# A change to a kernel

A Trainium2 kernel in Tile. Each change is traced through the code before it is run; then its result is given, and at the end why.

## The inputs

From the reference program:

~~~python
D_MODEL = 1024
BATCH = 1
SEQ = 256
DEPTH = 2
MEM_LEN = 256
DA_HEADS = 8
DA_HEAD_DIM = 64
DA_V_DIM = 2 * DA_HEAD_DIM
DA_WIDTH = DA_HEADS * DA_V_DIM
QK_WIDTH = DA_HEADS * 2 * DA_HEAD_DIM
LAMBDA_INIT_SCALE = 0.1
CONV_WIDTH = 512
CONV_K = 3
MEM_HEADS = 4
MEM_HEAD_DIM = 128
MEM_WIDTH = MEM_HEADS * MEM_HEAD_DIM
N_BRANCH = 3
ROPE_THETA = 10000.0
Q_BLOCK = 128
N_EXPERTS = 16
N_GROUPS = 4
EXPERTS_PER_GROUP = N_EXPERTS // N_GROUPS
TOP_K = 2
D_FF_EXPERT = 512
EXPERT_BLOCK = 128
LN_EPS = 1e-5
RMS_EPS = 1e-5
DEEPNORM_ALPHA = (2 * DEPTH) ** 0.25
DEEPNORM_BETA = (8 * DEPTH) ** -0.25
IN_SIZES = (QK_WIDTH, QK_WIDTH, DA_WIDTH, CONV_WIDTH, CONV_WIDTH, CONV_WIDTH, MEM_WIDTH, N_BRANCH * D_MODEL)
IN_COLS = sum(IN_SIZES)
IN_SPLITS = tuple(sum(IN_SIZES[:i + 1]) for i in range(len(IN_SIZES) - 1))
kernel_name = 'hybrid_diffattn_shortconv_memxattn_grouped_moe'
~~~

The reference program's inputs, by name, type and shape:

~~~text
x: float32 [1, 256, 1024]
mem: float32 [1, 256, 1024]
positions: int32 [1, 256]
w_in: float32 [2, 1024, 8192]
lambda_q1: float32 [2, 64]
lambda_k1: float32 [2, 64]
lambda_q2: float32 [2, 64]
lambda_k2: float32 [2, 64]
diff_subln_g: float32 [2, 128]
conv_w: float32 [2, 3, 512]
w_mem_kv: float32 [2, 1024, 1024]
w_br_attn: float32 [2, 1024, 1024]
w_br_conv: float32 [2, 512, 1024]
w_br_mem: float32 [2, 512, 1024]
w_out: float32 [2, 1024, 1024]
ln1_g: float32 [2, 1024]
ln1_b: float32 [2, 1024]
ln2_g: float32 [2, 1024]
ln2_b: float32 [2, 1024]
w_router: float32 [1024, 16]
router_bias: float32 [16]
w_exp_gate: float32 [2, 16, 1024, 512]
w_exp_up: float32 [2, 16, 1024, 512]
w_exp_down: float32 [2, 16, 512, 1024]
~~~

## The kernel

This version passes the check below. Parts that the changes do not touch are left out, as marked.

~~~python
import math
from contextlib import ExitStack, nullcontext
import numpy as np
import concourse.bass as bass
import concourse.tile as tile
from concourse import mybir
from concourse.bass import ds
from concourse._compat import with_exitstack
F32 = mybir.dt.float32
F32R = mybir.dt.float32r
BF = mybir.dt.bfloat16
I32 = mybir.dt.int32
AF = mybir.ActivationFunctionType
OP = mybir.AluOpType
AX = mybir.AxisListType
PE = mybir.EngineType.PE
D = 1024
S = 256
DEPTH = 2
H = 8
KD = D // 128
E = 16
EG = 4
CAP = 64
FF = 512
ALPHA = (2 * DEPTH) ** 0.25
EPS = 1e-5
NEG = -1.0e30
LAM = [0.8 - 0.6 * math.exp(-0.3 * l) for l in range(DEPTH)]
TWO_PI = 2.0 * math.pi
C1 = 6.28125
C2 = float(np.float32(math.floor((TWO_PI - C1) * 2 ** 20) / 2 ** 20))
C3 = float(np.float32(TWO_PI - C1 - C2))
MAGIC = 12582912.0
REV = (0, 0, 0, 1)
WARM = 20
WARM2 = 0
FILL = 20700
MTE = 14
IFE = 15
MAN = None
PU = 3
PG = 3
PH = 1
PA = 1
PC = 1
PD = 1
NU = 5
BETWEEN = 3
AHEAD = 8
MORE = 3
STEADY = 9
HL_BUFS = 6
S_BUFS = 12
X_BUFS = 3
L_BUFS = 15
@with_exitstack
def trunk(ctx: ExitStack, tc: tile.TileContext, x, mem, positions, w_in, lq1, lk1, lq2, lk2, subln, conv_w,
          w_kv, w_ba, w_bc, w_bm, w_out, ln1_g, ln1_b, ln2_g, ln2_b, w_router, r_bias, w_eg, w_eu, w_ed,
          cst, out):
    nc = tc.nc
    const = ctx.enter_context(tc.tile_pool(name="const", bufs=1))
    sb = ctx.enter_context(tc.tile_pool(name="sb", bufs=1))
    ps = ctx.enter_context(tc.tile_pool(name="ps", bufs=1, space=bass.MemoryType.PSUM))
    ctx.enter_context(tc.manual_schedule(engines={PE}))
    def bank(shape, tag="g", dtype=F32):
        return ps.tile(shape, dtype, name="ps_" + tag, tag=tag, bufs=4)
    def big(shape, dtype, name):
        return sb.tile(shape, dtype, name=name, tag="L", bufs=L_BUFS)
    def small(shape, dtype, name):
        return sb.tile(shape, dtype, name=name, tag="S", bufs=S_BUFS)
    def other(shape, dtype, name):
        return sb.tile(shape, dtype, name=name, tag="X", bufs=X_BUFS)
    def row_bcast(src, n):
        return bass.AP(tensor=src.tensor, offset=src.offset, ap=[[0, 128], [1, n]])
    def ws(w, c0):
        return [((slice(0, 8),), w[:, c0:c0 + 256].rearrange("(k p) n -> p k n", p=128))], (8, 256)
    def mv(w, r0, c0):
        return [((slice(0, 4),), w[r0:r0 + 512, c0:c0 + 512].rearrange("(k p) n -> p k n", p=128))], (4, 512)
    def part(w):
        return [mv(w, 0, 0), mv(w, 512, 0) + (True,)]
    def rows(w, r0):
        return [((slice(0, 2),), w[r0:r0 + 256, :].rearrange("(k p) n -> p k n", p=128))], (2, 1024)
    plan = []
    def plan_mem(l):
        plan.extend([ws(w_kv[l], 0), ws(w_kv[l], 256), mv(w_kv[l], 0, 512), mv(w_kv[l], 512, 512)])
    for l in range(DEPTH):
        wi = w_in[l]
        plan_mem(l)
        for p in range(4):
            plan += [ws(wi, p * 256), ws(wi, 1024 + p * 256)]
            if p % 2 == 0:
                c = 2048 + (p // 2) * 512
                plan += [mv(wi, 0, c), mv(wi, 512, c)]
        plan += [ws(wi, 4608), ws(wi, 4864)]
        for j in range(2):
            plan += [ws(wi, 4096 + j * 256), ws(wi, 3584 + j * 256), ws(wi, 3072 + j * 256)]
        for j in range(4):
            c = j * 256
            plan += [ws(wi, 5120 + i * 1024 + c) for i in range(3)]
            if 0 < j < 3:
                plan.append(rows(w_out[l], c - 256))
            plan.append(ws(w_ba[l], c))
            plan.append(([((slice(0, 4),), w_bc[l][:, c:c + 256].rearrange("(k p) n -> p k n", p=128)),
                          ((slice(4, 8),), w_bm[l][:, c:c + 256].rearrange("(k p) n -> p k n", p=128))],
                         (8, 256)))
        plan += [rows(w_out[l], 512), rows(w_out[l], 768)]
        plan += part(w_eg[l][0])
        for e in range(E):
            if e + 1 < E:
                plan += part(w_eu[l][e]) + part(w_eg[l][e + 1])
            if e + 2 == E:
                plan += part(w_eu[l][e + 1])
            plan += [mv(w_ed[l][e], 0, 0), mv(w_ed[l][e], 0, 512)]
    raws = {}
    state = {"fetched": 0, "taken": 0, "ahead": AHEAD}
    def fetch():
        i = state["fetched"]
        if i >= len(plan):
            return
        state["fetched"] = i + 1
        parts, (a, b) = plan[i][:2]
        t = sb.tile([128, a, b], F32, name="raw", tag="L", bufs=L_BUFS)
        for (sl,), src in parts:
            nc.sync.dma_start(t[:, sl, :], src)
        raws[i] = t
    def ahead(n=None):
        if n is not None:
            state["ahead"] = n
        while state["fetched"] < min(len(plan), state["taken"] + state["ahead"]):
            fetch()
    def after(ins):
        return tc.issue_after(ins.ins) if ins is not None else nullcontext()
    halves, ready = [], []
    def pump(n=1):
        while n > 0:
            if not halves:
                i = state["taken"]
                if i == len(plan):
                    return
                state["taken"] = i + 1
                raw = raws.pop(i)
                a, b = plan[i][1]
                for h in range(2):
                    if (a, b) == (8, 256):
                        halves.append((raw[:, :, h * 128:(h + 1) * 128], [128, 8, 128], False))
                    else:
                        halves.append((raw[:, h * (a // 2):(h + 1) * (a // 2), :], [128, a // 2, b],
                                       h == 1 and len(plan[i]) > 2))
            src, shape, _ = halves.pop(0)
            hi = sb.tile(shape, F32R, name="hi", tag="hi", bufs=HL_BUFS)
            lo = sb.tile(shape, F32R, name="lo", tag="lo", bufs=HL_BUFS)
            with after(state.get("act")):
                nc.scalar.activation(hi, src, AF.Copy)
            with after(state.get("dve")):
                nc.vector.tensor_tensor(lo, src, hi.bitcast(F32), op=OP.subtract)
            ready.append((hi, lo))
            n -= 1
            if halves and halves[0][2]:
                ready.append(halves.pop()[0])
            if not halves:
                ahead()
    def use():
        if not ready:
            pump()
        return ready.pop(0)
    def take():
        return use(), use()
    def split(hi, lo, src, scale=None):
        if scale is None:
            return (nc.scalar.activation(hi, src, AF.Copy),
                    nc.vector.tensor_tensor(lo, src, hi.bitcast(F32), op=OP.subtract))
        nc.scalar.activation(hi, src, AF.Copy, scale=scale)
        nc.vector.scalar_tensor_tensor(lo, src, scale, hi.bitcast(F32), op0=OP.mult, op1=OP.subtract)
    mm = nc.tensor.matmul
    def ws_block(dst, w, act, k0=0, n=8):
        (wh, wl), (ah, al) = w, act
        for k in range(n):
            mm(dst, wh[:, k0 + k, :], ah[:, k, :], start=(k == 0), stop=False)
            mm(dst, wh[:, k0 + k, :], al[:, k, :], start=False, stop=False)
        for k in range(n):
            mm(dst, wl[:, k0 + k, :], ah[:, k, :], start=False, stop=(k == n - 1))
    ones = const.tile([128, 128], F32, name="ones")
    jp = const.tile([128, 128], I32, name="jp")
    nc.gpsimd.iota(jp, pattern=[[1, 128]], base=0, channel_multiplier=-1)
    mts = {}
    def load_mem(l, eng):
        mt = big([128, 2, D], F32, "mt")
        for t in range(2):
            eng.dma_start(mt[:, t, :], mem[0, t * 128:(t + 1) * 128, :])
        mts[l] = mt
    load_mem(0, nc.sync)
    fetch()
    fetch()
    xt = big([128, 2, D], F32, "xt")
    for t in range(2):
        nc.sync.dma_start(xt[:, t, :], x[0, t * 128:(t + 1) * 128, :])
    ahead()
    posi = small([128, S], I32, "posi")
    nc.scalar.dma_start(posi, row_bcast(positions[0], S))
    cc = const.tile([128, 2], F32, name="cc")
    nc.scalar.dma_start(cc, cst)
    prow = small([62, 128], F32, "prow")
    r0 = 0
    for a, n in ((subln, DEPTH), (conv_w.rearrange("l i (b p) -> (l i b) p", p=128), 12 * DEPTH),
                 (ln1_g.rearrange("l (k p) -> (l k) p", p=128), KD * DEPTH),
                 (ln1_b.rearrange("l (k p) -> (l k) p", p=128), KD * DEPTH),
                 (lq1, 1), (lk1, 1), (lq2, 1), (lk2, 1)):
        src = a if n > 1 else bass.AP(tensor=a.tensor, offset=a.offset, ap=[[128, 1], [1, 128]])
        nc.gpsimd.dma_start(prow[r0:r0 + n, :], src)
        r0 += n
    wr_raw = small([128, KD, E], F32, "wr_raw")
    nc.gpsimd.dma_start(wr_raw, w_router.rearrange("(k p) e -> p k e", p=128))
    rb = const.tile([128, E], F32, name="rb")
    nc.gpsimd.dma_start(rb, row_bcast(r_bias, E))
    i64 = const.tile([128, CAP], F32, name="i64")
    nc.gpsimd.iota(i64, pattern=[[1, CAP]], base=1, channel_multiplier=0, allow_small_or_imprecise_dtypes=True)
    dec16 = const.tile([128, E], F32, name="dec16")
    nc.gpsimd.iota(dec16, pattern=[[-1, E]], base=E, channel_multiplier=0, allow_small_or_imprecise_dtypes=True)
    ident = const.tile([128, 128], F32, name="ident")
    nc.vector.tensor_scalar(ident, jp, 0.0, None, op0=OP.is_equal)
    identb = const.tile([128, 128], BF, name="identb")
    nc.vector.tensor_copy(identb, ident)
    before = const.tile([128, 128], BF, name="before")
    nc.vector.tensor_scalar(before, jp, 0.0, None, op0=OP.is_gt)
    cmask = const.tile([128, 128], F32, name="cmask")
    nc.vector.tensor_scalar(cmask, jp, 0.0, NEG, op0=OP.is_gt, op1=OP.mult)
    onesb = const.tile([128, 128], BF, name="onesb")
    nc.vector.memset(onesb, 1.0)
    nc.gpsimd.memset(ones, 1.0)
    mhalf = const.tile([128, 4], F32, name="mhalf")
    nc.gpsimd.memset(mhalf, -0.5)
    cmask2 = cmask[:, None, :].to_broadcast([128, 2, 128])
    def transposed(src):
        th, tl = big([128, KD, S], F32R, "th"), big([128, KD, S], F32R, "tl")
        for k in range(0, KD, 2):
            b = bank([128, 2, S])
            for a in range(2):
                for t in range(2):
                    nc.tensor.transpose(b[:, a, t * 128:(t + 1) * 128],
                                        src[:, t, (k + a) * 128:(k + a + 1) * 128], ident)
            state["last"] = split(th[:, k:k + 2, :], tl[:, k:k + 2, :], b)
        return th, tl
    def gain_shift(g, b):
        gb = big([128, 2, D], F32, "gb")
        nc.gpsimd.dma_start(gb[:, 0, :], row_bcast(g, D))
        nc.gpsimd.dma_start(gb[:, 1, :], row_bcast(b, D))
        return gb
    def rsqrt(v):
        nc.gpsimd.tensor_scalar(v, v, EPS, None, op0=OP.add)
        nc.gpsimd.tensor_tensor(v, v, mhalf[:, 0:1], op=OP.pow)
    def residual(xt, acc, st, t):
        sm = sb.tile([128, 2], F32, name="rsum", bufs=2)
        nm, rstd = st[:, 0, t:t + 1], st[:, 1, t:t + 1]
        for c in range(2):
            v = xt[:, t, c * 512:(c + 1) * 512]
            nc.vector.scalar_tensor_tensor(v, v, ALPHA, acc[c], op0=OP.mult, op1=OP.add, accum_out=sm[:, c:c + 1])
        nc.vector.tensor_scalar(nm, sm[:, 0:1], sm[:, 1:2], -1.0 / D, op0=OP.add, op1=OP.mult)
        sq = small([128, D], BF, "sqx")
        nc.scalar.activation(sq, xt[:, t, :], AF.Square, bias=nm, accum_out=rstd)
        nc.gpsimd.tensor_scalar(rstd, rstd, 1.0 / D, EPS, op0=OP.mult, op1=OP.add)
        nc.gpsimd.tensor_tensor(rstd, rstd, mhalf[:, 0:1], op=OP.pow)
    def normalise(dst, src, st, gb, t, step=D):
        nc.vector.scalar_tensor_tensor(dst[:, t, :], src[:, t, :], st[:, 0, t:t + 1], gb[:, 0, :],
                                       op0=OP.add, op1=OP.mult)
        for c in range(0, D, step):
            v, b = dst[:, t, c:c + step], gb[:, 1, c:c + step]
            nc.vector.scalar_tensor_tensor(v, v, st[:, 1, t:t + 1], b, op0=OP.mult, op1=OP.add)
    kv = {}
    def mem_units(l):
# ... lines 271 to 281 left out
        yield from mv_units(act, vm)
    def mv_units(act, dsts):
        ah, al = act
        b = [bank([128, 512]) for _ in range(2)]
# ... lines 286 to 302 left out
    for _ in range(NU):
# ... lines 304 to 306 left out
    for _ in units:
# ... lines 308 to 313 left out
    for name, quarter in (("sin", 0.0), ("cos", 0.25)):
# ... lines 315 to 329 left out
        tab = const.tile([128, S], F32, name=name)
# ... lines 331 to 338 left out
    def columns():
        b = bank([128, 62])
        nc.tensor.transpose(b, prow, ident[0:62, 0:62])
        pcol = const.tile([128, 62], F32, name="pcol")
        nc.vector.tensor_copy(pcol, b)
        lpr = const.tile([128, 2], F32, name="lpr")
# ... lines 345 to 348 left out
        for l in range(DEPTH):
            wg, wb = const.tile([128, KD, E], F32, name=f"wr{l}"), small([128, KD, E], F32, "wb")
# ... lines 351 to 355 left out
        par["subs"] = const.tile([128, DEPTH], F32, name="subs")
# ... lines 357 to 359 left out
    def sums(lpr, wbs):
        lexp = const.tile([128, 2, DEPTH], F32, name="lexp")
# ... lines 362 to 365 left out
        nlam = par["nlam"] = const.tile([128, DEPTH], F32, name="nlam")
# ... lines 367 to 370 left out
        mm(b, ones, wbs, start=True, stop=True)
        wsum = par["wsum"] = const.tile([128, DEPTH, E], F32, name="wsum")
        nc.scalar.activation(wsum, b[:, 0], AF.Copy)
        bw = par["bw"] = const.tile([128, DEPTH, E], F32, name="bw")
        nc.vector.tensor_tensor(bw, b[:, 1], rb[:, None, :].to_broadcast([128, DEPTH, E]), op=OP.add)
    def proj(l, xT, qk, vt, br, late2):
        def one():
            b = bank([128, 2, S])
            w = take()
            for i in range(2):
                ws_block(b[:, i, :], w[i], xT)
                yield 2600
            return b
# ... lines 384 to 423 left out
    def softmax_parts(b, width, scale, n=2):
        st = sb.tile([128, 3, 2], F32, name="smm", bufs=4)
        nc.vector.tensor_reduce(st[:, 0, :n], b, axis=AX.X, op=OP.max)
        nc.vector.tensor_scalar(st[:, 0, :n], st[:, 0, :n], -scale, None, op0=OP.mult)
        p = small([128, n, width], F32, "p")
        for c in range(n):
            nc.scalar.activation(p[:, c, :], b[:, c, :], AF.Exp, scale=scale, bias=st[:, 0, c:c + 1],
                                 accum_out=st[:, 1, c:c + 1])
        nc.vector.reciprocal(st[:, 2, :n], st[:, 1, :n])
        return p, st[:, 2, :]
    def attention(l, p, qk, vt, yT, fill, values):
# ... lines 435 to 437 left out
        for h in range(2):
            st = sb.tile([128, 3, 2, 2], F32, name="sm", bufs=4)
# ... lines 440 to 487 left out
        ss = sb.tile([128, 2, 2], F32, name="ss", bufs=2)
# ... lines 489 to 536 left out
    def mixers(l, xT, done):
# ... lines 538 to 540 left out
        def late():
            yT.extend([big([128, KD, S], F32R, "yh"), big([128, KD, S], F32R, "yl")])
        def late2():
            if "c" in br:
                return
            ch, cl = big([128, KD, S], F32R, "ch"), big([128, KD, S], F32R, "cl")
            br["c"] = ch[:, 0:4, :], cl[:, 0:4, :]
            br["m"] = ch[:, 4:8, :], cl[:, 4:8, :]
        gen = proj(l, xT, qk, vt, br, late2)
        def fill(ns):
            while ns > 0:
                try:
                    ns -= next(gen)
                except StopIteration:
                    return
        def values(i):
            while (i, "v") not in qk:
                next(gen)
# ... lines 559 to 573 left out
        for _ in gen:
            pass
        acc = None
# ... lines 577 to 631 left out
        return acc
    def turn(xt, t, copies):
        rT = []
        for k in range(0, KD, 4):
# ... lines 636 to 645 left out
    def scores(l, rT, lt, t):
        b = bank([E, 128])
        for k in range(KD):
            mm(b, wr[l][:, k, :], rT[k // 4][:, k % 4, :], start=(k == 0), stop=(k == KD - 1))
        return nc.scalar.activation(lt[:, t * 128:(t + 1) * 128], b, AF.Copy)
    def route(l, lt, st):
        def rt(shape, name, dtype=F32):
            return sb.tile(shape, dtype, name=name)
# ... lines 654 to 664 left out
        T = range(2)
# ... lines 666 to 669 left out
        oh = [rt(sh, f"oh{i}") for i in range(2)]
        def first_of_max(src, i, dst):
            v.tensor_reduce(mx[:, i, :], src, axis=AX.X, op=OP.max)
            for t in T:
                v.scalar_tensor_tensor(key[:, t], src[:, t], col(i, t), dec16, op0=OP.is_equal, op1=OP.mult)
            v.tensor_reduce(mx[:, 2 + i, :], key, axis=AX.X, op=OP.max)
            for t in T:
                v.tensor_scalar(dst[:, t], key[:, t], col(2 + i, t), None, op0=OP.is_equal)
# ... lines 678 to 692 left out
        slot = rt(sh, "slot")
        v.scalar_tensor_tensor(slot, b[:, 0:2, :], 1.0, asb, op0=OP.add, op1=OP.mult)
        warm(WARM2)
        yield slot
        cnti = rt([128, 1], "cnti", I32)
        v.tensor_reduce(cnti, b[:, 2, :], axis=AX.X, op=OP.max)
        g = nc.gpsimd
        w2, w1 = mx[:, 4, :], mx[:, 5, :]
        g.tensor_tensor(w2, mx[:, 1, :], mx[:, 0, :], op=OP.subtract)
        nc.scalar.activation(w2, w2, AF.Exp)
        g.tensor_scalar(w1, w2, 1.0, None, op0=OP.add)
        v.reciprocal(w1, w1)
        g.tensor_tensor(w2, w2, w1, op=OP.mult)
        gx, rem = rt(sh, "gx"), rt(sh, "rem")
        g.tensor_tensor(gw, oh[0], w1[:, :, None].to_broadcast(sh), op=OP.mult)
        g.tensor_tensor(rem, oh[1], w2[:, :, None].to_broadcast(sh), op=OP.mult)
        g.tensor_tensor(gw, gw, rem, op=OP.add)
        gp = rt([128, 2, E, 3], "gp", BF)
        g.tensor_copy(gp[:, :, :, 0], gw)
        g.tensor_tensor(rem, gw, gp[:, :, :, 0], op=OP.subtract)
        g.tensor_copy(gp[:, :, :, 1], rem)
        g.tensor_tensor(rem, rem, gp[:, :, :, 1], op=OP.subtract)
        g.tensor_copy(gp[:, :, :, 2], rem)
        g.tensor_scalar(gx, slot, CAP + 0.5, 1.0 / ALPHA, op0=OP.is_ge, op1=OP.mult)
        g.tensor_tensor(gx, gx, gw, op=OP.mult)
        yield gx, gp, cnti
    def overflow(l, xt, gx):
        xf = big([128, KD, S], F32, "xf")
        for k in range(0, KD, 2):
            b = bank([128, 2, S])
            for a in range(2):
                for t in range(2):
                    nc.tensor.transpose(b[:, a, t * 128:(t + 1) * 128],
                                        xt[:, t, (k + a) * 128:(k + a + 1) * 128], ident)
            nc.vector.tensor_copy(xf[:, k:k + 2, :], b)
        with tc.For_i(0, E, 1) as e:
            pr = []
            for w in (w_eg[l], w_eu[l]):
                b = [bank([128, FF]) for _ in range(2)]
                for k in range(KD):
                    wt = other([128, FF], F32, "wt")
                    nc.sync.dma_start(wt, w[ds(e, 1), k * 128:(k + 1) * 128, :].rearrange("o p n -> p (o n)"))
                    for t in range(2):
                        mm(b[t], xf[:, k, t * 128:(t + 1) * 128], wt, start=(k == 0), stop=(k == KD - 1))
                pr.append(b)
            hs = []
            for t in range(2):
                hx = other([128, FF], F32, "hx")
                nc.scalar.activation(hx, pr[0][t], AF.Silu)
                nc.vector.tensor_mul(hx, pr[1][t], hx)
                hs.append(hx)
            hT = big([128, 4, S], F32, "hTx")
            for t in range(2):
                b = bank([128, 4, 128])
                for f in range(4):
                    nc.tensor.transpose(b[:, f, :], hs[t][:, f * 128:(f + 1) * 128], ident)
                nc.vector.tensor_copy(hT[:, :, t * 128:(t + 1) * 128], b)
            for c in range(2):
                b = [bank([128, 512]) for _ in range(2)]
                for f in range(4):
                    wt = other([128, 512], F32, "wt")
                    nc.sync.dma_start(wt, w_ed[l][ds(e, 1), f * 128:(f + 1) * 128, c * 512:(c + 1) * 512]
                                      .rearrange("o p n -> p (o n)"))
                    for t in range(2):
                        mm(b[t], hT[:, f, t * 128:(t + 1) * 128], wt, start=(f == 0), stop=(f == 3))
                for t in range(2):
                    v = xt[:, t, c * 512:(c + 1) * 512]
                    nc.vector.scalar_tensor_tensor(v, b[t], gx[:, t, ds(e, 1)], v, op0=OP.mult, op1=OP.add)
    def warm(n):
        if n:
            b = bank([128, 4, 128])
            for _ in range(n):
                for i in range(4):
                    mm(b[:, i, :], identb, onesb, start=True, stop=True)
    def moe(l, xt, lt, st, gb):
        routing = route(l, lt, st)
        slot = next(routing)
        xh, xl = big([128, 2, D], F32R, "xh"), big([128, 2, D], F32R, "xl")
        for t in range(2):
            normalise(xt, xt, st, gb, t)
            nc.scalar.activation(xh[:, t, :], xt[:, t, :], AF.Copy)
            nc.vector.tensor_tensor(xl[:, t, :], xt[:, t, :], xh[:, t, :].bitcast(F32), op=OP.subtract)
        PF, XG, CT, GS = {}, {}, {}, {}
        def places(g):
            pf = small([128, 2, EG, CAP], F32R, "pf")
            ins = nc.vector.tensor_tensor(pf, i64[:, None, None, :].to_broadcast([128, 2, EG, CAP]),
                                          slot[:, :, g * EG:(g + 1) * EG, None].to_broadcast([128, 2, EG, CAP]),
                                          op=OP.is_equal)
            if g == 0:
                state["dve"] = ins
            PF[g] = pf
        def gather(g):
            h = [big([128, 4, EG, 2 * CAP], F32R, f"xg{i}") for i in range(2)]
            h.append(small([128, 2, EG, CAP], F32, "xgf"))
            XG[g] = h
            pf = PF[g]
            for k in range(KD):
                yield
                b = bank([128, 2, EG, CAP])
                for i, xs in enumerate((xh, xl)):
                    full = k >= KD - 2
                    for t in range(2):
                        mm(b[:, 0 if full else i], xs[:, t, k * 128:(k + 1) * 128], pf[:, t],
                           start=(t == 0 and not (full and i)), stop=(t == 1 and not (full and not i)))
                if full:
                    src, dst = b[:, 0], h[2][:, k - KD + 2]
                else:
                    src, dst = b, h[k // 4][:, k % 4].rearrange("p e (h s) -> p h e s", h=2)
                nc.scalar.activation(dst, src, AF.Copy)
        def scatter_maps(g):
            pd = small([128, 2 * EG, 2, CAP], BF, "pd")
            nc.scalar.activation(pd, PF[g].bitcast(F32).rearrange("p t e s -> p (t e) s")[:, :, None, :]
                                 .to_broadcast([128, 2 * EG, 2, CAP]), AF.Copy)
            yield
            b = bank([128, EG, 4])
            for e in range(EG):
                for t in range(2):
                    mm(b[:, e, 0:3], pd[:, t * EG + e], gp[:, t, g * EG + e, :], start=(t == 0), stop=(t == 1))
            gs = sb.tile([128, EG], F32, name="gs", bufs=2)
            nc.vector.tensor_reduce(gs, b[:, :, 0:3], axis=AX.X, op=OP.add)
            GS[g] = gs
            CT[g] = [small([128, 2, S], F32R, "ct") for _ in range(2)]
            for e in range(0, EG, 2):
                yield
                b = bank([128, 2, S])
                for i in range(2):
                    for t in range(2):
                        mm(b[:, i, t * 128:(t + 1) * 128], pd[:, t * EG + e + i], identb, start=True, stop=True)
                nc.scalar.activation(CT[g][e // 2], b, AF.Copy)
        def group(g):
            places(g)
            yield from gather(g)
            yield from scatter_maps(g)
            yield
        state["ahead"] = STEADY
        prep = group(0)
        next(prep)
        gx, gp, cnti = next(routing)
        next(routing, None)
        for _ in range(KD):
            next(prep)
        acc = [[bank([128, 512], "acc") for _ in range(2)] for _ in range(2)]
        def up(e, mids=None):
            b = bank([128, FF])
            xg = XG[e // EG]
            def one(n, w):
                for ww in w:
                    for kk in range(2):
                        mm(b, xg[n // 2][:, 2 * (n % 2) + kk, e % EG, :], ww[:, kk, :],
                           start=(n == 0 and kk == 0 and ww is w[0]), stop=(n == 2 and kk == 1 and ww is w[1]))
            one(0, use())
            one(1, use())
            w, plain = use(), use()
            for kk in range(2):
                mm(b[0:CAP], xg[2][:, kk, e % EG, :], plain[:, kk, :], start=False, stop=False)
            if mids:
                mids()
            one(2, w)
            return b
        def copied(b):
            r = small([CAP, FF], F32, "up")
            nc.scalar.activation(r, b[CAP:128], AF.Copy)
            return r
        def total(b, r):
            nc.vector.tensor_tensor(r, b[0:CAP], r, op=OP.add)
            return r
        def gated(e, u, g):
            nc.vector.scalar_tensor_tensor(g, u, GS[e // EG][0:CAP, e % EG:e % EG + 1], g,
                                           op0=OP.mult, op1=OP.mult)
            return g
        def hidden(gate):
            b = bank([128, 4, CAP])
            for f in range(4):
                nc.tensor.transpose(b[:, f, :], gate[:, f * 128:(f + 1) * 128], ident[0:CAP, 0:CAP])
            h = small([128, 4, 2 * CAP], F32R, "hT")
            split(h[:, :, 0:CAP], h[:, :, CAP:], b)
            return h
        def down(h, between):
            ys = []
            for c in range(2):
                b = bank([128, 512])
                for i in range(2):
                    w = use()
                    for ww in w:
                        for kk in range(2):
                            f = 2 * i + kk
                            mm(b, h[:, f, :], ww[:, kk, :], start=(f == 0 and ww is w[0]),
                               stop=(f == 3 and ww is w[1]))
                yh, yl = small([128, 512], F32R, "yh"), small([128, 512], F32R, "yl")
                split(yh, yl, b)
                ys.append((yh, yl))
                if c == 0:
                    between()
            return ys
        def combine(e, ys, cs=(0, 1)):
            ct = CT[e // EG][e % EG // 2]
            for t in range(2):
                for c in cs:
                    for i in range(2):
                        mm(acc[t][c], ct[:, e % 2, t * 128:(t + 1) * 128], ys[c][i],
                           start=(e == 0 and i == 0), stop=(e == E - 1 and i == 1))
        g = up(0)
        g = total(g, copied(g))
        state["act"] = state["dve"] = None
        for _ in prep:
            pass
        nc.scalar.activation(g, g, AF.Silu)
        pump(3)
        ctx2 = tc.manual_schedule(engines=MAN) if MAN else nullcontext()
        with ctx2:
            pend, u = None, None
            for e in range(E):
                if e + 1 < E:
                    u = up(e)
                    pump(PU)
                    u = total(u, copied(u))
                h = gated(e, u, g)
                if e % EG == 0 and e // EG + 1 < E // EG:
                    prep = group(e // EG + 1)
                if e % EG < 3:
                    for _ in range(4):
                        next(prep, None)
                if e == E - 5:
                    xt = big([128, 2, D], F32, "xt")
                    for t in range(2):
                        nc.vector.tensor_tensor(xt[:, t, :], xl[:, t, :].bitcast(F32), xh[:, t, :].bitcast(F32),
                                                op=OP.add)
                if e == E - 4 and l + 1 < DEPTH:
                    load_mem(l + 1, nc.gpsimd)
                if e == MTE and l + 1 < DEPTH:
                    mT[l + 1] = transposed(mts.pop(l + 1))
                hT = []
                if e + 1 < E:
                    def middle():
                        pump(PG)
                        hT.append(hidden(h))
                        pump(PH)
                    gb_ = up(e + 1, middle)
                    r = copied(gb_)
                    pump(PA)
                    g = total(gb_, r)
                    nc.scalar.activation(g, g, AF.Silu)
                else:
                    hT.append(hidden(h))
                if pend is not None:
                    combine(*pend)
                if e + 2 == E:
                    u = up(e + 1)
                    u = total(u, copied(u))
                pump(PC)
                pend = e, down(hT[0], lambda: pump(PD))
                if e == IFE:
                    most = nc.values_load(cnti[0:1, 0:1], min_val=0, max_val=S)
                    with tc.If(most > CAP):
                        overflow(l, xt, gx)
            for c in range(2):
                combine(*pend, (c,))
        return xt, acc
    for l in range(DEPTH):
        gb, rT, st = [], [], sb.tile([128, 2, 2], F32, name="lnst", bufs=2)
        lt = small([E, S], F32, "lt")
        def done(t, acc):
            if t == 0:
                gb.append(gain_shift(ln1_g[l], ln1_b[l]))
            if t == 2:
                rT.append(turn(xt, 0, REV[0:2]))
                return
            residual(xt, acc[t], st, t)
            if t == 1:
                scores(l, rT[0], lt, 0)
                rT.append(turn(xt, 1, REV[2:4]))
                state["act"] = scores(l, rT[1], lt, 1)
        mixers(l, xT, done)
        xt, acc = moe(l, xt, lt, st, gb[0])
        last = l + 1 == DEPTH
        gb, st = gain_shift(ln2_g[l], ln2_b[l]), sb.tile([128, 2, 2], F32, name="lnst", bufs=2)
        for t in range(2):
            residual(xt, acc[t], st, t)
        src, xt = xt, big([128, 2, D], F32, "xt")
        for t in range(2):
            normalise(xt, src, st, gb, t, 512 if last else D)
            if last:
                for c in range(2):
                    sl = slice(c * 512, (c + 1) * 512)
                    (nc.sync, nc.scalar)[c].dma_start(out[0, t * 128:(t + 1) * 128, sl], xt[:, t, sl])
        if not last:
            units = mem_units(l + 1)
            ns = 0
            while ns < FILL:
                ns += next(units)
            xT = transposed(xt)
            for _ in units:
                pass
_INS = ['x', 'mem', 'positions', 'w_in', 'lambda_q1', 'lambda_k1', 'lambda_q2', 'lambda_k2', 'diff_subln_g',
        'conv_w', 'w_mem_kv', 'w_br_attn', 'w_br_conv', 'w_br_mem', 'w_out', 'ln1_g', 'ln1_b', 'ln2_g', 'ln2_b',
        'w_router', 'router_bias', 'w_exp_gate', 'w_exp_up', 'w_exp_down']
def _consts():
    inv = (10000.0 ** (-np.arange(0, 64, 2, dtype=np.float64) / 64)).astype(np.float32)
    sign = np.where((np.arange(128) // 32) % 2 == 0, -1.0, 1.0).astype(np.float32)
    return np.stack([np.tile(inv, 4), sign], axis=1)
def kernel(**inputs):
    import concourse.bacc as bacc
    from concourse.bass_utils import run_bass_kernel_spmd
    nc = bacc.Bacc("TRN2", target_bir_lowering=False, num_devices=1)
    arrays, args = {}, []
    for name in _INS:
        a = np.ascontiguousarray(inputs[name])
        arrays["in_" + name] = a
        args.append(nc.dram_tensor("in_" + name, a.shape, mybir.dt.from_np(a.dtype), kind="ExternalInput").ap())
    arrays["consts"] = _consts()
    args.append(nc.dram_tensor("consts", arrays["consts"].shape, F32, kind="ExternalInput").ap())
    args.append(nc.dram_tensor("out_0", (1, S, D), F32, kind="ExternalOutput").ap())
    with tile.TileContext(nc) as tc:
        trunk(tc, *args)
    r = run_bass_kernel_spmd(nc, [arrays], core_ids=[0])
    return r.results[0]["out_0"]
~~~

## The check

Each version is built for the chip and then run in the instruction-level simulator with its race detector on. The run must end, and the outputs must be finite and agree with the reference within bounds. A version can fail by a data race, a semaphore race, a deadlock, NaN or inf, wrong values, a read of memory that it has not written, or a refusal by the build. The simulator fills memory that was never written with NaN and refuses most reads of bytes that still belong to an earlier tile. Tile gives a tile its slot at its first write; tiles of one tag take their slots in the order in which the code first writes them, while other ready work may be reordered; a deadlock over slots is found when the kernel is built.

## Change 1, to the kernel above

~~~diff
--- before.py
+++ after.py
@@ -36,15 +36,6 @@
 WARM = 20
 WARM2 = 0
 FILL = 20700
-MTE = 14
-IFE = 15
-MAN = None
-PU = 3
-PG = 3
-PH = 1
-PA = 1
-PC = 1
-PD = 1
 NU = 5
 BETWEEN = 3
 AHEAD = 8
@@ -77,8 +68,8 @@
         return [((slice(0, 8),), w[:, c0:c0 + 256].rearrange("(k p) n -> p k n", p=128))], (8, 256)
     def mv(w, r0, c0):
         return [((slice(0, 4),), w[r0:r0 + 512, c0:c0 + 512].rearrange("(k p) n -> p k n", p=128))], (4, 512)
-    def part(w):
-        return [mv(w, 0, 0), mv(w, 512, 0) + (True,)]
+    def proj_tiles(w, p):
+        return [mv(w[2 * p + i], r, 0) for r in (0, 512) for i in range(2)]
     def rows(w, r0):
         return [((slice(0, 2),), w[r0:r0 + 256, :].rearrange("(k p) n -> p k n", p=128))], (2, 1024)
     plan = []
@@ -105,13 +96,13 @@
                           ((slice(4, 8),), w_bm[l][:, c:c + 256].rearrange("(k p) n -> p k n", p=128))],
                          (8, 256)))
         plan += [rows(w_out[l], 512), rows(w_out[l], 768)]
-        plan += part(w_eg[l][0])
-        for e in range(E):
-            if e + 1 < E:
-                plan += part(w_eu[l][e]) + part(w_eg[l][e + 1])
-            if e + 2 == E:
-                plan += part(w_eu[l][e + 1])
-            plan += [mv(w_ed[l][e], 0, 0), mv(w_ed[l][e], 0, 512)]
+        plan += proj_tiles(w_eg[l], 0) + proj_tiles(w_eu[l], 0)
+        for p in range(E // 2):
+            if p + 1 < E // 2:
+                plan += proj_tiles(w_eg[l], p + 1)
+            plan += [mv(w_ed[l][2 * p + i], 0, c) for c in (0, 512) for i in range(2)]
+            if p + 1 < E // 2:
+                plan += proj_tiles(w_eu[l], p + 1)
     raws = {}
     state = {"fetched": 0, "taken": 0, "ahead": AHEAD}
     def fetch():
@@ -143,11 +134,10 @@
                 a, b = plan[i][1]
                 for h in range(2):
                     if (a, b) == (8, 256):
-                        halves.append((raw[:, :, h * 128:(h + 1) * 128], [128, 8, 128], False))
+                        halves.append((raw[:, :, h * 128:(h + 1) * 128], [128, 8, 128]))
                     else:
-                        halves.append((raw[:, h * (a // 2):(h + 1) * (a // 2), :], [128, a // 2, b],
-                                       h == 1 and len(plan[i]) > 2))
-            src, shape, _ = halves.pop(0)
+                        halves.append((raw[:, h * (a // 2):(h + 1) * (a // 2), :], [128, a // 2, b]))
+            src, shape = halves.pop(0)
             hi = sb.tile(shape, F32R, name="hi", tag="hi", bufs=HL_BUFS)
             lo = sb.tile(shape, F32R, name="lo", tag="lo", bufs=HL_BUFS)
             with after(state.get("act")):
@@ -156,10 +146,14 @@
                 nc.vector.tensor_tensor(lo, src, hi.bitcast(F32), op=OP.subtract)
             ready.append((hi, lo))
             n -= 1
-            if halves and halves[0][2]:
-                ready.append(halves.pop()[0])
             if not halves:
                 ahead()
+    def whole():
+        assert not halves and not ready
+        i = state["taken"]
+        state["taken"] = i + 1
+        ahead()
+        return raws.pop(i)
     def use():
         if not ready:
             pump()
@@ -782,43 +776,41 @@
                 state["dve"] = ins
             PF[g] = pf
         def gather(g):
-            h = [big([128, 4, EG, 2 * CAP], F32R, f"xg{i}") for i in range(2)]
-            h.append(small([128, 2, EG, CAP], F32, "xgf"))
-            XG[g] = h
+            xg = XG[g] = big([128, KD, EG * CAP], F32, "xg")
             pf = PF[g]
-            for k in range(KD):
-                yield
-                b = bank([128, 2, EG, CAP])
-                for i, xs in enumerate((xh, xl)):
-                    full = k >= KD - 2
-                    for t in range(2):
-                        mm(b[:, 0 if full else i], xs[:, t, k * 128:(k + 1) * 128], pf[:, t],
-                           start=(t == 0 and not (full and i)), stop=(t == 1 and not (full and not i)))
-                if full:
-                    src, dst = b[:, 0], h[2][:, k - KD + 2]
+            for k in range(0, KD, 2):
+                b = bank([128, 2, EG * CAP])
+                for a in range(2):
+                    yield
+                    for i, xs in enumerate((xh, xl)):
+                        for t in range(2):
+                            mm(b[:, a], xs[:, t, (k + a) * 128:(k + a + 1) * 128], pf[:, t],
+                               start=(i == 0 and t == 0), stop=(i == 1 and t == 1))
+                if k % 4:
+                    nc.vector.tensor_copy(xg[:, k:k + 2], b)
                 else:
-                    src, dst = b, h[k // 4][:, k % 4].rearrange("p e (h s) -> p h e s", h=2)
-                nc.scalar.activation(dst, src, AF.Copy)
+                    nc.scalar.activation(xg[:, k:k + 2], b, AF.Copy)
         def scatter_maps(g):
-            pd = small([128, 2 * EG, 2, CAP], BF, "pd")
-            nc.scalar.activation(pd, PF[g].bitcast(F32).rearrange("p t e s -> p (t e) s")[:, :, None, :]
-                                 .to_broadcast([128, 2 * EG, 2, CAP]), AF.Copy)
+            pd = small([128, 2, 2, 2 * CAP], BF, "pd")
+            nc.scalar.activation(pd, PF[g].bitcast(F32).rearrange("p t (i e) s -> p t i (e s)", i=2), AF.Copy)
             yield
-            b = bank([128, EG, 4])
-            for e in range(EG):
+            b = bank([128, 2, 2, 4])
+            for i in range(2):
                 for t in range(2):
-                    mm(b[:, e, 0:3], pd[:, t * EG + e], gp[:, t, g * EG + e, :], start=(t == 0), stop=(t == 1))
-            gs = sb.tile([128, EG], F32, name="gs", bufs=2)
-            nc.vector.tensor_reduce(gs, b[:, :, 0:3], axis=AX.X, op=OP.add)
+                    e = g * EG + 2 * i
+                    mm(b[:, i, :, 0:3], pd[:, t, i], gp[:, t, e:e + 2, :], start=(t == 0), stop=(t == 1))
+            gs = sb.tile([128, 2], F32, name="gs", bufs=2)
+            for j in range(2):
+                r = slice(j * CAP, (j + 1) * CAP)
+                nc.vector.tensor_reduce(gs[r], b[r, :, j, 0:3], axis=AX.X, op=OP.add)
             GS[g] = gs
-            CT[g] = [small([128, 2, S], F32R, "ct") for _ in range(2)]
-            for e in range(0, EG, 2):
-                yield
-                b = bank([128, 2, S])
-                for i in range(2):
-                    for t in range(2):
-                        mm(b[:, i, t * 128:(t + 1) * 128], pd[:, t * EG + e + i], identb, start=True, stop=True)
-                nc.scalar.activation(CT[g][e // 2], b, AF.Copy)
+            yield
+            b = bank([128, 2, S])
+            for i in range(2):
+                for t in range(2):
+                    mm(b[:, i, t * 128:(t + 1) * 128], pd[:, t, i], identb, start=True, stop=True)
+            CT[g] = small([128, 2, S], F32R, "ct")
+            nc.scalar.activation(CT[g], b, AF.Copy)
         def group(g):
             places(g)
             yield from gather(g)
@@ -832,121 +824,96 @@
         for _ in range(KD):
             next(prep)
         acc = [[bank([128, 512], "acc") for _ in range(2)] for _ in range(2)]
-        def up(e, mids=None):
+        state["act"] = state["dve"] = None
+        both = (slice(0, CAP), slice(CAP, 2 * CAP))
+        def project(p, mid=None):
             b = bank([128, FF])
-            xg = XG[e // EG]
-            def one(n, w):
-                for ww in w:
-                    for kk in range(2):
-                        mm(b, xg[n // 2][:, 2 * (n % 2) + kk, e % EG, :], ww[:, kk, :],
-                           start=(n == 0 and kk == 0 and ww is w[0]), stop=(n == 2 and kk == 1 and ww is w[1]))
-            one(0, use())
-            one(1, use())
-            w, plain = use(), use()
-            for kk in range(2):
-                mm(b[0:CAP], xg[2][:, kk, e % EG, :], plain[:, kk, :], start=False, stop=False)
-            if mids:
-                mids()
-            one(2, w)
+            xg, c = XG[p // 2], (p % 2) * 2 * CAP
+            for h in range(2):
+                w = whole(), whole()
+                for kk in range(4):
+                    k = 4 * h + kk
+                    for i in range(2):
+                        mm(b[both[i]], xg[:, k, c + i * CAP:c + (i + 1) * CAP], w[i][:, kk, :],
+                           start=(k == 0), stop=(k == KD - 1))
+                if h == 0 and mid:
+                    mid()
             return b
-        def copied(b):
-            r = small([CAP, FF], F32, "up")
-            nc.scalar.activation(r, b[CAP:128], AF.Copy)
+        def silu(b):
+            r = small([128, FF], F32, "gate")
+            nc.scalar.activation(r, b, AF.Silu)
             return r
-        def total(b, r):
-            nc.vector.tensor_tensor(r, b[0:CAP], r, op=OP.add)
-            return r
-        def gated(e, u, g):
-            nc.vector.scalar_tensor_tensor(g, u, GS[e // EG][0:CAP, e % EG:e % EG + 1], g,
-                                           op0=OP.mult, op1=OP.mult)
+        def gated(p, u, g):
+            nc.vector.scalar_tensor_tensor(g, u, GS[p // 2][:, p % 2:p % 2 + 1], g, op0=OP.mult, op1=OP.mult)
             return g
-        def hidden(gate):
-            b = bank([128, 4, CAP])
+        def hidden(h):
+            b = bank([128, 4, 128])
             for f in range(4):
-                nc.tensor.transpose(b[:, f, :], gate[:, f * 128:(f + 1) * 128], ident[0:CAP, 0:CAP])
-            h = small([128, 4, 2 * CAP], F32R, "hT")
-            split(h[:, :, 0:CAP], h[:, :, CAP:], b)
-            return h
-        def down(h, between):
+                nc.tensor.transpose(b[:, f, :], h[:, f * 128:(f + 1) * 128], ident)
+            hT = small([128, 4, 128], F32, "hT")
+            nc.scalar.activation(hT[:, 0:2], b[:, 0:2], AF.Copy)
+            nc.vector.tensor_copy(hT[:, 2:4], b[:, 2:4])
+            return hT
+        def down(h):
             ys = []
             for c in range(2):
                 b = bank([128, 512])
-                for i in range(2):
-                    w = use()
-                    for ww in w:
-                        for kk in range(2):
-                            f = 2 * i + kk
-                            mm(b, h[:, f, :], ww[:, kk, :], start=(f == 0 and ww is w[0]),
-                               stop=(f == 3 and ww is w[1]))
+                w = whole(), whole()
+                for f in range(4):
+                    for i in range(2):
+                        mm(b[both[i]], h[:, f, both[i]], w[i][:, f, :], start=(f == 0), stop=(f == 3))
                 yh, yl = small([128, 512], F32R, "yh"), small([128, 512], F32R, "yl")
                 split(yh, yl, b)
                 ys.append((yh, yl))
-                if c == 0:
-                    between()
             return ys
-        def combine(e, ys, cs=(0, 1)):
-            ct = CT[e // EG][e % EG // 2]
+        def combine(p, ys, cs=(0, 1)):
+            ct = CT[p // 2]
             for t in range(2):
                 for c in cs:
                     for i in range(2):
-                        mm(acc[t][c], ct[:, e % 2, t * 128:(t + 1) * 128], ys[c][i],
-                           start=(e == 0 and i == 0), stop=(e == E - 1 and i == 1))
-        g = up(0)
-        g = total(g, copied(g))
-        state["act"] = state["dve"] = None
+                        mm(acc[t][c], ct[:, p % 2, t * 128:(t + 1) * 128], ys[c][i],
+                           start=(p == 0 and i == 0), stop=(p == E // 2 - 1 and i == 1))
+        def steps(n):
+            for _ in range(n):
+                next(prep, None)
+        last = E // 2 - 1
+        g = silu(project(0))
         for _ in prep:
             pass
-        nc.scalar.activation(g, g, AF.Silu)
-        pump(3)
-        ctx2 = tc.manual_schedule(engines=MAN) if MAN else nullcontext()
-        with ctx2:
-            pend, u = None, None
-            for e in range(E):
-                if e + 1 < E:
-                    u = up(e)
-                    pump(PU)
-                    u = total(u, copied(u))
-                h = gated(e, u, g)
-                if e % EG == 0 and e // EG + 1 < E // EG:
-                    prep = group(e // EG + 1)
-                if e % EG < 3:
-                    for _ in range(4):
-                        next(prep, None)
-                if e == E - 5:
-                    xt = big([128, 2, D], F32, "xt")
-                    for t in range(2):
-                        nc.vector.tensor_tensor(xt[:, t, :], xl[:, t, :].bitcast(F32), xh[:, t, :].bitcast(F32),
-                                                op=OP.add)
-                if e == E - 4 and l + 1 < DEPTH:
+        u = project(0)
+        pend = None
+        for p in range(last + 1):
+            h = gated(p, u, g)
+            if p % 2 == 0 and p // 2 + 1 < E // EG:
+                prep = group(p // 2 + 1)
+            if p == last - 1:
+                xt = big([128, 2, D], F32, "xt")
+                for t in range(2):
+                    nc.vector.tensor_tensor(xt[:, t, :], xl[:, t, :].bitcast(F32), xh[:, t, :].bitcast(F32),
+                                            op=OP.add)
+                if l + 1 < DEPTH:
                     load_mem(l + 1, nc.gpsimd)
-                if e == MTE and l + 1 < DEPTH:
+            hT = []
+            if p < last:
+                steps(4)
+                g = silu(project(p + 1, lambda: hT.append(hidden(h))))
+            else:
+                if l + 1 < DEPTH:
                     mT[l + 1] = transposed(mts.pop(l + 1))
-                hT = []
-                if e + 1 < E:
-                    def middle():
-                        pump(PG)
-                        hT.append(hidden(h))
-                        pump(PH)
-                    gb_ = up(e + 1, middle)
-                    r = copied(gb_)
-                    pump(PA)
-                    g = total(gb_, r)
-                    nc.scalar.activation(g, g, AF.Silu)
-                else:
-                    hT.append(hidden(h))
-                if pend is not None:
-                    combine(*pend)
-                if e + 2 == E:
-                    u = up(e + 1)
-                    u = total(u, copied(u))
-                pump(PC)
-                pend = e, down(hT[0], lambda: pump(PD))
-                if e == IFE:
-                    most = nc.values_load(cnti[0:1, 0:1], min_val=0, max_val=S)
-                    with tc.If(most > CAP):
-                        overflow(l, xt, gx)
-            for c in range(2):
-                combine(*pend, (c,))
+                hT.append(hidden(h))
+            if pend is not None:
+                combine(*pend)
+            steps(4)
+            pend = p, down(hT[0])
+            steps(4)
+            if p < last:
+                u = project(p + 1)
+            else:
+                most = nc.values_load(cnti[0:1, 0:1], min_val=0, max_val=S)
+                with tc.If(most > CAP):
+                    overflow(l, xt, gx)
+        for c in range(2):
+            combine(*pend, (c,))
         return xt, acc
     for l in range(DEPTH):
         gb, rT, st = [], [], sb.tile([128, 2, 2], F32, name="lnst", bufs=2)
~~~

### Trace

1. The hunks in order.
 - Constants: MTE, IFE, MAN, PU, PG, PH, PA, PC and PD go.
 - Plan: `part` becomes `proj_tiles`, with expert pairs interleaved.
 - `pump`: the plain-half path goes. `whole()` hands out an unsplit raw tile (tag L).
 - `gather`: one `xg` [128,8,256] F32 in tag L, and banks [128,2,256].
 - `scatter_maps`: `pd` [128,2,2,128], a bank [128,2,2,4], `gs` [128,2], one `ct`.
 - Expert loop: 8 pairs, with F32 matmuls into partitions 0:64 and 64:128 of one bank. New names are `project`, `silu`, `hidden`, `down`, `combine`, `steps`.

2. Removed names. The printed uses of the nine constants and of `part` all lie in removed lines. `halves` entries become 2-tuples, and `src, shape = halves.pop(0)` matches. A use in an unprinted line cannot be seen.

3. Does plan order match consumption? The plan is eg pair 0, eu pair 0, then per p: eg(p+1), ed(p), eu(p+1).
 - The code runs `project(0)` for the gate and `project(0)` for u. Each trip then runs `project(p+1, ...)`, `down`, `project(p+1)`.
 - Inside `proj_tiles`, r is outer and i inner. `project` takes two tiles per h, so w[0], w[1] are the two experts at rows 512h.
 - Down tiles have c outer and i inner, as `down` takes them.
 - At p=7 there are no further projections in either list. Each layer uses 4·16+4·8 = 96 tiles in both.

4. `assert not halves and not ready` needs the mixers to end with every split half used. The last mixer entries are `rows(w_out[l], 512)` and `rows(w_out[l], 768)`, each making two halves. Their consumer is left out (mixers, out_proj). The printed `state["act"]` gate, set after the second `scores`, fits splits that were made inside the old `up(0)`. Within printed code nothing pumps between `mixers` and the first `whole()`. This stays an unseen condition, not a fault.

5. Are the raw bytes there when `whole()` returns? `ahead()` runs after `taken` rises and before `raws.pop(i)`, so index i is always fetched. The DMA-to-matmul wait is a tracked tile dependency.

6. Can tag L (15 slots) deadlock? After a pair of `whole()` calls, fetched is taken+9, so 9+2 = 11 raws are live.
 - p=0: xh, xl, old xg and new xg make 15, which fits. The raw that takes the last slot is a future tile. Its wait would in any case be cleared by matmuls that do not need it.
 - p=6 has no new group: at the top 9 raws, xg, xh, xl, xt and mt make 14. xh and xl end with the xt add, leaving 11+xg+xt+mt = 14 during `project(7)`.
 - p=7: after `project(7)` xg is done. 9 raws, xt, mt, th and tl make 13. In `down`, 11+xt+th+tl = 14.
 - The If: 9+xt+th+tl+xf+hTx = 14.
 No cycle appears. Each L slot stays 8 KiB: xg is 8·256·4 = 8192 bytes.

7. Generator timing. A group yields 8 times in `gather`, 2 in `scatter_maps` and once at the end, 11 in all.
 - Group 0: one `next`, then 8, reaches the yield after `pd`. `gp` is bound before that. `project(0)` reads a complete xg, and `for _ in prep` finishes gs and ct.
 - p=0: `steps(4)` three times gives 12, exhausting group 1. At p=1 `project(2)` reads XG[1], which exists. Trips 2 and 4 build groups 2 and 3 alike. At p=6 the exhausted generator returns None.

8. Do the g banks (4) lock up, since `gather` now holds a bank across a yield? The first `steps(4)` ends with bank k=2 half written. `project` takes a second bank and `hidden` a third, the latter emptied by copies. The next `steps(4)` finishes k=2, evacuates it and takes k=4. `down` then adds banks while k=6 may be held. The old u bank is read by `gated` at the top of the trip. No instruction that frees a bank waits on a fifth.

9. Accumulation bits in `gather`. For a=0 four matmuls run, start on (i=0,t=0), stop on (1,1). The a=1 start clears the bits of the bank, but a=0 is complete and data are kept. The output b[:, a] is [128,256] while pf[:, t] is [128,4,64]. Element counts and order agree. Whether the builder wants equal rank is not stated.

10. `project` opens two groups in one bank: partitions 0:64 and 64:128, interleaved, both with start at k=0. Does the second start wipe the first? The Trainium skill's PSUM page puts the zero region at bank × written quadrants, and calls groups in different quadrants of a bank independent. Quadrants 0–1 and 2–3 are disjoint, so both sums survive. Output start 64 is a permitted column tile. Both operands start at partition 0 with K=128, so there is a single row tile and no row-tile collision. `down` has the same shape.

11. Scatter algebra. pd[:, t, i] has columns (e,s) for pair i. The product with gp[:, t, e:e+2, :] is [128,2,3]. Row block j needs column j, and `b[r, :, j, 0:3]` reduces [64,2,3] to gs[r] [64,2]. Both halves are written, so no row of gs is left unset. gs column i is read as `GS[p // 2][:, p % 2:...]`: correct. Two buffers cover groups g and g+1.

12. ct is pd transposed: row (e,s), token column. `combine` contracts 128 slots of both experts at once, and ys rows hold the same order through `both`. Start is at p=0, stop at p=7, i=1. pd in bf16 holds only 0 and 1, so it is exact.

13. `hidden`: ACT reads b[:, 0:2] and DVE b[:, 2:4], one bank. Could they collide? The Trainium skill's PSUM page makes concurrent reads by two engines in one bank and quadrant an error. Tile's bank-overlap tracking serializes a same-bank pair of two engines within one tensor, which closes this.

14. Tag S (12): pf, pd, two ct, two gates, hT and four yh/yl make 11. The preceding pair's `combine` is issued before `down` writes the next four. All sizes are at most 2 KiB.

15. Values: xg is the sum xh+xl and the weights are plain F32, so precision is not below the split version. `gated` has one PSUM input, u. `transposed(mts.pop(l + 1))` follows the `load_mem` issued at p=6. The overflow branch still gets the rebuilt xt, and xt is built after group 3's gather.

16. Weighing: no printed line yields a failure. The riskiest new access is the pair of interleaved groups in one bank, closed by the per-quadrant zero region. The residual risk is the assertion on unseen mixer pumps and the rank of the gather output, both of which would show at build. A pass is expected.

Verdict before the run: it passes the check (chance of passing: 73 in 100).

### Result

The version passed the check. It also gave the right result on a Trainium2 chip.

## Why change 1 passed

A near version read memory that it had not written, or went out of bounds:

~~~text
RuntimeError: Attempt to read data for sbuf tensor xg_3824 (id: 447) accessed memory that's potentially conflicting with
  - raw_3430 (line 114, id: 403)
~~~

From that version to this one:

~~~diff
--- before.py
+++ after.py
@@ -879,5 +879,6 @@
         last = E // 2 - 1
         g = silu(project(0))
-        steps(8)
+        for _ in prep:
+            pass
         u = project(0)
         pend = None
@@ -895,5 +896,5 @@
             hT = []
             if p < last:
-                steps(2)
+                steps(4)
                 g = silu(project(p + 1, lambda: hT.append(hidden(h))))
             else:
@@ -903,7 +904,7 @@
             if pend is not None:
                 combine(*pend)
-            steps(2)
+            steps(4)
             pend = p, down(hT[0])
-            steps(2)
+            steps(4)
             if p < last:
                 u = project(p + 1)
~~~

The riskiest point is whether `XG[p // 2]` is complete when `project` reads it. `gather` is a generator that yields before each k, eight times. It writes `xg[:, k:k + 2]` only after the second matmul set of a pair, so `xg[:, 6:8]` is written on the ninth `next`. A whole group has eleven yields. The passing loop calls `steps(4)` three times in trip 0, twelve `next` calls, so group 1 is finished there. Trip 1's `project(2, ...)`, the first reader of `XG[1]`, then finds all of it. Groups 2 and 3 repeat this in trips 2 and 4.

The near version spread the work: three `steps(2)` give six calls in trip 0, and trip 1's first `steps(2)` makes eight. The generator then stands at its eighth yield, before k=7's matmuls and the copy into `xg[:, 6:8]`. `project(2)` reads those columns anyway. The message names `xg_3824` conflicting with `raw_3430`, a tile of the same tag L, which fits an unwritten part of `xg` still holding an earlier raw; that it is group 1 is likely, as the message names no group. The other edited line, `steps(8)`, also finishes group 0, so it is not the fault. The rule, that a reader must follow the write in code order, comes from the code and the message.

The trace in hindsight. Step 7 decided it: it counts eleven yields, finds that twelve calls exhaust group 1 in trip 0, and places `project(2)` after that. These counts hold on recount, as do the 96 tiles of step 3, the 15 slots of step 6 and the 11 of step 14.

One detail of step 1 is false: `hidden`, `down` and `combine` are not new names, since the kernel before the change already defines them and the change rewrites them. 

Steps 4 and 9 left doubts. The left-out mixer lines do leave `halves` and `ready` empty, since the assertion did not stop the build. The builder accepts the output `b[:, a]` against the moving operand `pf[:, t]` of a different rank. The chip run also gave the right result with the two interleaved groups of step 10 on separate partition halves of one bank.

To carry over. When a change spreads a generator's writes over loop trips, count the `next` calls made before the first reader, and check that the last write stands before the yield at which those calls stop, not just after it.
